# A change to a kernel

A Trainium2 kernel in Tile. Each change is traced through the code before it is run; then its result is given, and at the end why.

## The inputs

From the reference program:

~~~python
D_MODEL = 1024
BATCH = 1
SEQ = 1024
DEPTH = 1
DEC_BATCH = 8
DEC_SEQ = 4
PAST_LEN = 4096
PAGE_SIZE = 128
ATTN_WIDTH = D_MODEL // 2
HEAD_DIM = 64
N_HEADS = ATTN_WIDTH // HEAD_DIM
N_KV_HEADS = 2
GROUP = N_HEADS // N_KV_HEADS
KV_WIDTH = N_KV_HEADS * HEAD_DIM
WINDOW = 128
POOL_WIDTH = D_MODEL - ATTN_WIDTH
POOL_WINDOWS = (2, 4, 8, 16)
N_POOL_GROUPS = len(POOL_WINDOWS)
POOL_GROUP_WIDTH = POOL_WIDTH // N_POOL_GROUPS
POOL_STATE = max(POOL_WINDOWS) - 1
IN_WIDTH = ATTN_WIDTH + 2 * KV_WIDTH + POOL_WIDTH
MIX_WIDTH = ATTN_WIDTH + POOL_WIDTH
D_FF = ((8 * D_MODEL + 3 * 256 - 1) // (3 * 256)) * 256
PLE_DIM = 256
EPS = 1e-6
kernel_name = "hymba_pool_swa_sink_decoder_step"
_drawn_inputs = setup_inputs
def setup_inputs(seed: int = 0) -> dict:
    key = jax.random.key(seed)
    ks = jax.random.split(key, 24)
    f32 = jnp.float32
    def nrm(k, shape, scale):
        return jax.random.normal(k, shape, f32) * scale
    def gain(k, shape):
        return 1.0 + 0.1 * jax.random.normal(k, shape, f32)
    return {
        "x_prompt": nrm(ks[0], (BATCH, SEQ, D_MODEL), 1.0),
        "x_sample": nrm(ks[1], (DEC_BATCH, DEC_SEQ, D_MODEL), 1.0),
        "p_prompt": nrm(ks[2], (DEPTH, BATCH, SEQ, PLE_DIM), 1.0),
        "p_sample": nrm(ks[3], (DEPTH, DEC_BATCH, DEC_SEQ, PLE_DIM), 1.0),
        "cache_k": nrm(ks[4], (DEPTH, DEC_BATCH, WINDOW, N_KV_HEADS, HEAD_DIM), 1.0),
        "cache_v": nrm(ks[5], (DEPTH, DEC_BATCH, WINDOW, N_KV_HEADS, HEAD_DIM), 1.0),
        "state_pool": nrm(ks[6], (DEPTH, DEC_BATCH, POOL_STATE, POOL_WIDTH), 1.0),
        "norm_mix_pre": gain(ks[7], (DEPTH, D_MODEL)),
        "norm_mix_post": gain(ks[8], (DEPTH, D_MODEL)),
        "norm_ffn_pre": gain(ks[9], (DEPTH, D_MODEL)),
        "norm_ffn_post": gain(ks[10], (DEPTH, D_MODEL)),
        "w_in": nrm(ks[11], (DEPTH, D_MODEL, IN_WIDTH), D_MODEL ** -0.5),
        "w_out": nrm(ks[12], (DEPTH, MIX_WIDTH, D_MODEL), MIX_WIDTH ** -0.5),
        "attn_sinks": nrm(ks[13], (DEPTH, N_HEADS), 0.5),
        "w_pool": nrm(ks[14], (DEPTH, N_POOL_GROUPS, POOL_GROUP_WIDTH, POOL_GROUP_WIDTH), POOL_GROUP_WIDTH ** -0.5),
        "pool_scale": gain(ks[15], (DEPTH, POOL_WIDTH)),
        "w_gate": nrm(ks[16], (DEPTH, D_MODEL, D_FF), D_MODEL ** -0.5),
        "w_up": nrm(ks[17], (DEPTH, D_MODEL, D_FF), D_MODEL ** -0.5),
        "w_down": nrm(ks[18], (DEPTH, D_FF, D_MODEL), D_FF ** -0.5),
        "w_ple": nrm(ks[19], (DEPTH, PLE_DIM, D_MODEL), PLE_DIM ** -0.5),
        "w_ple_gate": nrm(ks[20], (DEPTH, D_MODEL, D_MODEL), D_MODEL ** -0.5),
    }
def setup_inputs(seed=0):
    import zlib
    import numpy as np
    out = dict(_drawn_inputs(seed))
    spreads = {}
    factors = {'attn_sinks': 8.0}
    for name, (base, spread) in spreads.items():
        noise = np.random.default_rng([zlib.crc32(name.encode()), seed]).standard_normal(out[name].shape)
        drawn = base * np.exp(spread * noise) if base else spread * noise
        out[name] = __import__('jax').numpy.asarray(drawn.astype(out[name].dtype))
    for name, factor in factors.items():
        out[name] = (out[name] * factor).astype(out[name].dtype)
    return out
~~~

## The kernel

This version passes the check below. Parts that the changes do not touch are left out, as marked.

~~~python
from contextlib import ExitStack
import numpy as np
import concourse.bass as bass
import concourse.tile as tile
from concourse import mybir
from concourse._compat import with_exitstack
from concourse.masks import make_identity
F32 = mybir.dt.float32
F32R = mybir.dt.float32r
AF = mybir.ActivationFunctionType
ALU = mybir.AluOpType
AX = mybir.AxisListType
NOSYNC = mybir.DependencyInfo(mybir.DependencyClass.NoSync, mybir.DependencyReason.DATA)
P = 128
D = 1024
KC = D // P
SEQ = 1024
NDEC, DSEQ = 8, 4
T = SEQ + NDEC * DSEQ
G = 3
N = T // G
NS = (N,) * G
OFF = tuple(N * g for g in range(G + 1))
NX = N
TB = 3
WIN = 128
NB = SEQ // WIN
PW = (2, 4, 8, 16)
PST = 15
FFC = 22
SLAB = 2
NSLAB = FFC // SLAB
QN = T // 4
HN = 2 * QN
PITCH = 320
PARTS = {0: ((1, 0, 0, 352),), 1: ((0, 352, 0, 176), (1, 352, 176, 176)), 2: ((0, 0, 0, 352),)}
FIRST = 14
LOOK = 4
PLE = 256
EPS = 1e-6
NEG = -1.0e30
UPRE = 16
UEXT = PST + DSEQ
ULEN = UPRE + SEQ + NDEC * UEXT
W_PAIRS = 4
W_RAW = 3
ROWS = 11
WARM = 8
A_SLOTS = 28
@with_exitstack
def trunk_kernel(
# ... lines 52 to 70 left out
    ck,
    cv,
    st,
    y_o,
    kp_o,
    vp_o,
    pp_o,
    ks_o,
    vs_o,
    vn_o,
    ps_o,
):
    nc = tc.nc
    te, ve, se, ge = nc.tensor, nc.vector, nc.scalar, nc.gpsimd
    cpool = ctx.enter_context(tc.tile_pool(name="cpool", bufs=1))
    wpool = ctx.enter_context(tc.tile_pool(name="wpool", bufs=1))
    apool = ctx.enter_context(tc.tile_pool(name="apool", bufs=1))
    spool = ctx.enter_context(tc.tile_pool(name="spool", bufs=2))
    singles = ExitStack()
    psum = [singles.enter_context(tc.tile_pool(name="psum", bufs=8, space=bass.MemoryType.PSUM))]
    dpool = ctx.enter_context(tc.tile_pool(name="dpool", bufs=1, space=bass.MemoryType.DRAM))
    cnt = [0]
    def nm(s):
        cnt[0] += 1
        return f"{s}{cnt[0]}"
    def act_tile(shape, dt=F32, s="a"):
        return apool.tile(shape, dt, tag="a", bufs=A_SLOTS, name=nm(s))
    def half(g, dt=F32, s="h"):
        return act_tile([P, 4, NS[g]], dt, s)
    pinned = [False]
    def mt(out, src):
        ins = te.transpose(out, src, ident)
        if pinned[0]:
            tc.keep_in_program_order(ins)
    def mm(*args, **kw):
        ins = te.matmul(*args, **kw)
        if pinned[0]:
            tc.keep_in_program_order(ins)
    def pair():
        return psum[0].tile([P, 2, 512], F32, tag="p", name=nm("b"))
    def bank():
        return psum[0].tile([P, 512], F32, tag="b", name=nm("b"))
    def tmp(n, s="t", dt=F32):
        return spool.tile([P, n], dt, tag="row", bufs=ROWS, name=nm(s), padded_shape=[P, HN])
    def row(s="r"):
        return tmp(HN, s).rearrange("p (i n) -> p i n", n=QN)
    def runs(dt=F32, s="f"):
        return act_tile([P, 4, PITCH], dt, s)[:, :, :QN]
    def by_chunk(a):
        return a.rearrange("p (c i) n -> p c i n", i=2)
    def const(shape, src=None, s="c", dt=F32):
        t = cpool.tile(shape, dt, name=nm(s))
        if src is not None:
            nc.scalar.dma_start(t, src)
        return t
    gn = const([P, 4, KC], gains)
    psc, skp, skd = const([P, 4]), const([P, 8]), const([P, 2])
    ident = const([P, P])
    make_identity(nc, ident)
    ones = const([P, P])
    ge.memset(ones, 1.0)
    mean_r = const([P, P], dt=F32R)
    ge.tensor_scalar(mean_r, ones, 1.0 / D, None, op0=ALU.mult)
    epst = const([P, 1])
    ge.memset(epst, EPS)
    plan = []
    fixed = [False]
    kept = [False]
    def keep(ins):
        if kept[0]:
            tc.keep_in_program_order(ins)
        return ins
    def fix(ins):
        if fixed[0]:
            tc.keep_in_program_order(ins)
    def split(hi, lo, src):
        fix(se.copy(hi, src))
        fix(ve.tensor_tensor(lo, src, hi.bitcast(F32), op=ALU.subtract))
    raws, pairs = {}, {}
    in_a = set()
    queued = []
    def queue(ins):
        if queued and queued[0] is not None:
            tc.add_manual_dep(ins.ins, queued[0], NOSYNC, reason="order of loads")
        if queued:
            queued[0] = ins.ins.name
    def w_load(j):
        if j >= len(plan) or j in raws:
            return
        src, shape = plan[j]
        t = act_tile(shape) if j in in_a else wpool.tile(shape, F32, tag="wr", bufs=W_RAW, name=nm("wr"))
        queue(keep(nc.sync.dma_start(t, src)))
        raws[j] = t
    def w_tile(shape, s):
        return wpool.tile(shape, F32R, tag="wp", bufs=2 * W_PAIRS, name=nm(s))
    def w_split(j, home=None):
        if j >= len(plan) or j in pairs:
            return
        w_load(j)
        shape = plan[j][1]
        hi, lo = (home(shape, F32R) if home else w_tile(shape, s) for s in ("wh", "wl"))
        split(hi, lo, raws[j])
        pairs[j] = (hi, lo)
    def weights(j, ahead=W_PAIRS - 1):
        for i in range(j, j + ahead + 1):
            w_split(i)
            w_load(i + 1)
        return pairs[j]
    def add_plan(src, shape):
        plan.append((src, shape))
        return len(plan) - 1
    U0 = [add_plan(w_in[6 + c], [P, KC, P]) for c in range(4)]
    WK = add_plan(w_in[0], [P, KC, P])
    WV = add_plan(w_in[1], [P, KC, P])
    WQ = [add_plan(w_in[2 + c], [P, KC, P]) for c in range(4)]
    WOP = [add_plan(w_out_a[1, j], [P, 4, 256]) for j in range(2)]
    WOA, WO = [], []
# ... lines 188 to 190 left out
    ITEMS = []
    def item(kind, *js):
        ITEMS.append((kind, js))
        return len(ITEMS) - 1
    def direct_item(src, shape):
        return item("direct", add_plan(src, shape))
    def row_plan(c, i):
        return add_plan(w_gu[c, i], [P, KC, P])
    AHEAD = [(c, (0,)) for c in range(FIRST)]
    AHEAD += [(c, (1,)) for c in range(FIRST)]
    AHEAD += [(c, (0, 1)) for c in range(FIRST, FFC)]
    WA = [item("direct", row_plan(c, 0)) for c, _ in AHEAD]
    WG = []
# ... lines 204 to 207 left out
    SETS = [list(range(i, min(i + 2, NSLAB))) for i in range(0, NSLAB, 2)]
    DOWN = ("P1", "P2", "S2", "S3", "P4", "S1", "S4")
    PLAIN = {"P1": "11", "P2": "12", "P4": "22"}
    DFORM = ("S3", "S1", "S2", "S4")
    OPERAND = {"P1": "B11", "P2": "B21", "P4": "T4", "S2": "T2", "S3": "T3", "S1": "T1", "S4": "B22"}
    WDN = {}
    down_d = [dpool.tile([P, len(ps), 4, 512], F32, name=nm("dd")) for ps in SETS]
    def down_quarter(q, e):
        ps = SETS[e]
        r, c = int(q[1]) - 1, int(q[0]) - 1
        return w_dn[ps[0] : ps[0] + len(ps), c, :, r, :].rearrange("s p n -> p s n")
    for k in DOWN:
        for e, ps in enumerate(SETS):
            if k in PLAIN:
                src = down_quarter(PLAIN[k], e)
            else:
                src = down_d[e][:, :, DFORM.index(k), :]
            WDN[k, e] = direct_item(src, [P, len(ps), 512])
    PAIRS = ((5, 4), (7, 6), (1, 0), (3, 2))
    FORMS = ("S2", "S4", "S3", "S1")
    LATE = ("S4", "S1", "S2", "S3", "P4")
    gate_d = [dpool.tile([P, 4, 2, 512], F32, name=nm("gd")) for _ in range(4)]
# ... lines 230 to 241 left out
    made = {}
    until = [len(WA)]
    def plans(kind, js):
        return () if kind == "loaded" else js[:1] if kind == "half" else js
    def half_tile(j, k):
        t = w_tile([P, KC, P], "w2")
        hl = t[:, 0:4, :], t[:, 4:8, :]
        split(*hl, raws[j][:, k : k + 4, :])
        return hl
    def need(k, ahead=LOOK):
        for i in range(len(made), max(k + 1, min(k + ahead + 1, until[0]))):
            kind, js = ITEMS[i]
            if kind == "loaded":
                made[i] = w_tile([P, 2, 512], "wf")
                queue(nc.sync.dma_start(made[i].bitcast(F32), js[0]))
                continue
            for j in plans(kind, js):
                w_load(j)
            if kind == "direct":
                w_split(js[0], act_tile if i == WE[1] else None)
                made[i] = pairs[js[0]]
            else:
                made[i] = half_tile(*js)
            for kind, js in ITEMS[i + 1 : min(i + 3, until[0])]:
                for j in plans(kind, js):
                    w_load(j)
        return made[k]
    now, dve = [0.0], [0.0]
    chains = []
    share = [0.6]
    def step(ch):
        try:
            load, wait = next(ch[0])
        except StopIteration:
            chains.remove(ch)
            return
        dve[0] = max(dve[0], now[0]) + load / share[0]
        ch[1] = dve[0] + wait
    def turn(n):
        now[0] += n
        for ch in [ch for ch in chains if ch[2]] or list(chains):
            while ch in chains and ch[1] <= now[0]:
                step(ch)
    def chain(steps, wait=0, alone=False):
        chains.append([steps, now[0] + wait, alone])
    def finish(ch_list):
        for ch in ch_list:
            for _ in ch[0]:
                pass
            chains.remove(ch)
    def gemm(ps, ops, start=True, stop=True, onto=False):
        last = len(ops) - 1
        kw = dict(skip_group_check=True) if onto else {}
        start = start and not onto
        for i, (wh, wl, xh, xl) in enumerate(ops):
            mm(ps, wh, xh, start=start and i == 0, stop=False, **kw)
            mm(ps, wh, xl, start=False, stop=False, **kw)
            mm(ps, wl, xh, start=False, stop=stop and i == last, **kw)
            turn(3 * ps.shape[-1] / N)
    def ops8(w, xs):
        wh, wl = w
        return [
            (wh[:, k, :], wl[:, k, :], xs[k // 4][0][:, k % 4, :], xs[k // 4][1][:, k % 4, :])
            for k in range(KC)
        ]
    ordered = [True]
    def order(ins):
        if ordered[0]:
            tc.keep_in_program_order(ins)
    summed = []
    def rstd_steps(acc, wait=8, refine=10):
        n = acc.shape[1]
        hl = [tmp(n, "hl", F32R) for _ in range(2)]
        order(se.copy(hl[0], acc))
        order(ve.tensor_tensor(hl[1], acc, hl[0].bitcast(F32), op=ALU.subtract))
        summed.append(n)
        yield 4, wait
        if n == HN:
            ps = pair()[:, :, :QN]
            two = [ps[:, i, :] for i in range(2)]
        else:
            ps = bank()[:, :n]
            two = [ps]
        m = n // len(two)
        for i, v in enumerate(two):
            for h in range(2):
                mm(v, mean_r, hl[h][:, i * m : (i + 1) * m], start=h == 0, stop=h == 1)
        sq, low = tmp(n, "sq"), tmp(n, "lw")
        def like_ps(a):
            return a.rearrange("p (i n) -> p i n", n=m) if len(two) > 1 else a
        order(se.activation(like_ps(acc), ps, AF.Abs_reciprocal_sqrt, bias=epst))
        order(se.activation(sq, acc, AF.Square))
        order(se.activation(low, acc, AF.Identity, scale=-0.5))
        yield 0, refine
        order(ve.scalar_tensor_tensor(like_ps(sq), ps, epst, like_ps(sq), op0=ALU.add, op1=ALU.mult))
        order(ve.scalar_tensor_tensor(acc, sq, 3.0, low, op0=ALU.subtract, op1=ALU.mult))
        return acc
    def acc_tile(g):
        return tmp(NS[g], "acc")
    def sum_halves(sqs, g, pin=lambda ins: ins):
        a, b = sqs
        add = pin(ve.tensor_tensor(a, a, b, op=ALU.add))
        if g == 1:
            order(add)
        pin(ve.tensor_tensor(a[:, 0:2, :], a[:, 0:2, :], a[:, 2:4, :], op=ALU.add))
        acc = acc_tile(g)
        pin(ve.tensor_tensor(acc, a[:, 0, :], a[:, 1, :], op=ALU.add))
        return acc
    def bc4(r):
        return r.unsqueeze(1).to_broadcast([P, 4, r.shape[1]])
    def load(dst, src):
        tc.keep_in_program_order(nc.sync.dma_start(dst, src))
    tc.keep_in_program_order(se.activation(const([P, 1]), epst, AF.Abs_reciprocal_sqrt))
    warm = bank()
    for _ in range(WARM):
        te.matmul(warm[:, :P], ones, ones, start=True, stop=True)
    xr = {}
    def x_load(g, h, n=1):
        xr[g, h] = half(g, s="xr")
        for c in range(0, 4, 4 // n):
            cs = slice(c, c + 4 // n)
            k = slice(4 * h + c, 4 * h + c + 4 // n)
            load(xr[g, h][:, cs, :], x[:, k, OFF[g] : OFF[g + 1]])
    xs, acc1, r1 = [[None] * 2 for _ in range(G)], [None] * G, [None] * G
    def x_operand(g, h, behind=False):
        t = xr[g, h]
        hi, lo = half(g, F32R), half(g, F32R)
        for c in range(4):
            gc = gn[:, 0, 4 * h + c : 4 * h + c + 1]
            fix(se.activation(hi[:, c, :], t[:, c, :], AF.Identity, scale=gc))
            ins = ve.scalar_tensor_tensor(
                lo[:, c, :], t[:, c, :], gc, hi[:, c, :].bitcast(F32), op0=ALU.mult, op1=ALU.subtract
            )
            (order if behind else fix)(ins)
        xs[g][h] = hi, lo
    def x_squares(g):
        sqs = [xr[g, h] for h in range(2)]
        for t in sqs:
            fix(se.activation(t, t, AF.Square))
        acc1[g] = sum_halves(sqs, g)
    def u_load(c, h):
        j = U0[c]
        if h == 0:
            shape = plan[j][1]
            raws[j] = act_tile(shape) if c == 3 else wpool.tile(shape, F32, tag="wr", bufs=W_RAW, name=nm("wr"))
        load(raws[j][:, 4 * h : 4 * h + 4, :], plan[j][0][:, 4 * h : 4 * h + 4, :])
    def u_split(c, h):
        j = U0[c]
        if h == 0:
            pairs[j] = w_tile(plan[j][1], "wh"), w_tile(plan[j][1], "wl")
        split(*(t[:, 4 * h : 4 * h + 4, :] for t in pairs[j]), raws[j][:, 4 * h : 4 * h + 4, :])
    u_load(0, 0)
    x_load(0, 0, 2)
    for c in range(1, 4):
        u_load(c, 0)
    x_load(0, 1)
    for c in range(2):
        u_load(c, 1)
    x_load(1, 0)
    for c in range(2, 4):
        u_load(c, 1)
    x_load(1, 1)
    fixed[0] = True
    u_split(0, 0)
    x_operand(0, 0)
# ... lines 407 to 409 left out
    for c in range(2):
        u_split(c, 1)
    x_load(2, 0)
    x_operand(1, 0)
    for c in range(2, 4):
        u_split(c, 1)
    x_squares(0)
    fixed[0] = False
    x_operand(1, 1)
    x_load(2, 1)
    for dst, src in ((psc, pscale), (skp, sink_p), (skd, sink_d)):
        load(dst, src)
    wpl = wpool.tile([P, 4, P], F32, tag="wr", bufs=W_RAW, name="wpl")
    nc.sync.dma_start(wpl, w_pool)
    mixp, mixa = [None] * G, [None] * G
    def mix_tiles(g):
        return half(g, F32R, "mh"), half(g, F32R, "ml")
# ... lines 427 to 433 left out
    nc.scalar.dma_start(pfx, pfix)
    nc.sync.dma_start(stt, st)
    def toks(a, g):
        lo, hi = UPRE + OFF[g], UPRE + min(SEQ, OFF[g + 1])
        parts = [(a[:, lo:hi], slice(0, hi - lo))]
        if hi - lo < NS[g]:
            d = a[:, UPRE + SEQ : ULEN].rearrange("p (b t) -> p b t", t=UEXT)
            parts.append((d[:, :, PST:], slice(hi - lo, NS[g])))
        return parts
    def like(a, v):
        return a.rearrange("p (b t) -> p b t", t=DSEQ) if len(v.shape) == 3 else a
    us, ups = [], {}
    for c in range(4):
# ... lines 447 to 449 left out
    def u_decode(c):
        return us[c][:, UPRE + SEQ : ULEN].rearrange("p (b t) -> p b t", t=UEXT)
    def u_prod(c, g, h):
        if h == 0:
            ups[c, g] = bank()
        ps = ups[c, g][:, : NS[g]]
        wh, wl = pairs[U0[c]]
        xh, xl = xs[g][h]
        if g:
            for k in range(4):
                mm(ps, wh[:, 4 * h + k, :], xh[:, k, :], start=h == 0 and k == 0, stop=False)
                mm(ps, wh[:, 4 * h + k, :], xl[:, k, :], start=False, stop=False)
                mm(ps, wl[:, 4 * h + k, :], xh[:, k, :], start=False, stop=h == 1 and k == 3)
            return
        for k in range(4):
            mm(ps, wh[:, 4 * h + k, :], xh[:, k, :], start=h == 0 and k == 0, stop=False)
            mm(ps, wh[:, 4 * h + k, :], xl[:, k, :], start=False, stop=False)
        for k in range(4):
            mm(ps, wl[:, 4 * h + k, :], xh[:, k, :], start=False, stop=h == 1 and k == 3)
    def u_evict(c, g):
        for v, cols in toks(us[c], g):
            ve.tensor_tensor(v, like(ups[c, g][:, cols], v), like(r1[g][:, cols], v), op=ALU.mult)
    def u_norm(steps, g):
        try:
            next(steps)
        except StopIteration as e:
            r1[g] = e.value
    pinned[0] = True
    norms = [None] * G
    norms[0] = rstd_steps(acc1[0])
# ... lines 480 to 484 left out
    u_norm(norms[0], 0)
    x_operand(2, 0, behind=True)
    u_norm(norms[0], 0)
    x_squares(1)
    ordered[0] = False
    for c in range(4):
        u_evict(c, 0)
# ... lines 492 to 502 left out
    for c in range(4):
        u_evict(c, 1)
        se.copy(u_decode(c)[:, :, 0:PST], stt[:, c])
    split(wplh, wpll, wpl)
    norms[2] = rstd_steps(acc1[2])
# ... lines 508 to 538 left out
    def u_mix(c):
        for g in range(G):
            ps = bank()
            hi, lo = mixp[g][0][:, c, :], mixp[g][1][:, c, :]
            gemm(ps[:, : NS[g]], [(wplh[:, c, :], wpll[:, c, :], hi, lo)])
            gc = psc[:, c : c + 1]
            se.activation(hi, ps[:, : NS[g]], AF.Identity, scale=gc)
            ve.scalar_tensor_tensor(lo, ps[:, : NS[g]], gc, hi.bitcast(F32), op0=ALU.mult, op1=ALU.subtract)
# ... lines 547 to 562 left out
    kT, vT, qT = qkv[0], qkv[1], qkv[2:]
    pinned[0] = False
    misc = act_tile([P, 6, P])
    qd, am, vdec = misc[:, 0, :], misc[:, 1:5, :], misc[: NDEC * DSEQ, 5, :]
    QS = P + DSEQ
# ... lines 568 to 579 left out
    for h in range(2):
        ps = bank()
# ... lines 582 to 584 left out
        four = ps.rearrange("p (b c) -> p b c", c=P)
        se.copy(vtok[:, 4 * h : 4 * h + 4, :], four)
        se.copy(vmix[0:64, 4 * h : 4 * h + 4, :], four[0:64])
        n = 4 - h
        se.copy(vmix[64:P, 4 * h + 1 : 4 * h + 1 + n, :], four[64:P, :n])
    ps = bank()
    te.transpose(ps[: NDEC * DSEQ, :P], vT[:, SEQ:], ident)
    se.copy(vdec, ps[: NDEC * DSEQ, :P])
    def put(o, lo_tok, n):
        v = o[:, : 4 * n].rearrange("p (c t) -> p c t", t=n)
        at = lo_tok
        while at < lo_tok + n:
# ... lines 597 to 602 left out
            dst = slice(at - OFF[g], at - OFF[g] + m)
            se.copy(hi[:, :, dst], src)
            ve.tensor_tensor(lo[:, :, dst], src, hi[:, :, dst].bitcast(F32), op=ALU.subtract)
            at += m
    def softmax(t, nh, scale, sk, nsk):
        mx = spool.tile([P, nh], F32, tag="mx", name=nm("mx"))
        ve.tensor_reduce(mx, t, axis=AX.X, op=ALU.max)
        nmx = spool.tile([P, nh], F32, tag="nmx", name=nm("nmx"))
        ve.scalar_tensor_tensor(nmx, mx, -scale, nsk, op0=ALU.mult, op1=ALU.min)
        es = spool.tile([P, nh], F32, tag="es", name=nm("es"))
        ve.tensor_tensor(es, sk, nmx, op=ALU.add)
        se.activation(es, es, AF.Exp)
        sm = spool.tile([P, nh], F32, tag="sm", name=nm("sm"))
        for c in range(nh):
            se.activation(
                t[:, c, :], t[:, c, :], AF.Exp, bias=nmx[:, c : c + 1], scale=scale, accum_out=sm[:, c : c + 1]
            )
        ve.tensor_tensor(sm, sm, es, op=ALU.add)
        ve.reciprocal(sm, sm)
        nk = t.shape[2]
        ge.tensor_tensor(t, t, sm.unsqueeze(2).to_broadcast([P, nh, nk]), op=ALU.mult)
    def m4(i, n=4):
        return am[:, i, :].unsqueeze(1).to_broadcast([P, n, WIN])
    def v4(a):
        return a.rearrange("p (c k) -> p c k", k=WIN)
    def scores(b):
# ... lines 629 to 633 left out
        for c in range(4):
            for kv in range(2):
                rows = slice(64 * kv, 64 * kv + 64)
                at = (c % per) * w * WIN
                mm(
                    both[kv][c // per][:, at : at + w * WIN],
                    qT[c][rows, b * WIN : (b + 1) * WIN],
                    kT[rows, first : first + w * WIN],
                    start=True,
                    stop=True,
                )
        for kv in range(2):
            tk = t[:, 4 * kv : 4 * kv + 4, :]
            if b:
                for i in range(2):
                    two = both[kv][i].rearrange("p (c w k) -> p c w k", w=2, k=WIN)
                    th = tk[:, 2 * i : 2 * i + 2, :]
                    se.copy(th, two[:, :, 0, :])
                    ve.copy_predicated(th, m4(0, 2).bitcast(mybir.dt.int32), two[:, :, 1, :])
            else:
# ... lines 654 to 671 left out
    def values(b, parts):
        ptx, pty = parts
        heads = [(slice(64 * kv, 64 * kv + 64), slice(4 * kv, 4 * kv + 4)) for kv in range(2)]
        if not b:
            o = bank()
            for cols, hs in heads:
                mm(o[cols, :], vtok[:, b, cols], ptx[:, hs, :], start=True, stop=True)
            put(o, 0, WIN)
            return
        os2 = [bank() for _ in range(2)]
        halves = [slice(0, 64), slice(64, P)]
        for cols, hs in heads:
            for o, qs in zip(os2, halves):
                mm(o[cols, :256], vmix[:, b, cols], ptx[:, hs, qs], start=True, stop=False)
        for kv, (cols, hs) in enumerate(heads):
            for i in range(2):
                lo = (i + kv) % 2
                qs = halves[lo]
                mm(os2[lo][cols, :256], vtok[qs, b - 1 + lo, cols], pty[qs, hs, qs], start=False, stop=True)
        for o, qs in zip(os2, halves):
            put(o, b * WIN + qs.start, 64)
    ckt = act_tile([P, NDEC, WIN])
    cvt = act_tile([P, NDEC, P])
    NK = WIN + NDEC * DSEQ
# ... lines 696 to 699 left out
    def dscores():
        t = act_tile([P, 2, NK])
        kvs = [(kv, slice(64 * kv, 64 * kv + 64), bank()) for kv in range(2)]
        for b in range(NDEC):
            for _, rows, ps in kvs:
                mm(ps[:, :WIN], qm[rows, b * P : (b + 1) * P], ckt[rows, b, :], start=b == 0, stop=b == NDEC - 1)
        for _, rows, ps in kvs:
            mm(ps[:, WIN:NK], qd[rows], kT[rows, SEQ:], start=True, stop=True)
        for kv, _, ps in kvs:
            ve.tensor_tensor(t[:, kv, :], ps[:, :NK], dmt[:, kv, :], op=ALU.add)
        softmax(t, 2, 0.125, skd, nskd)
        return t
    def dturned(t):
        pt = act_tile([P, 4, P])
        ps = bank()
        for kv in range(2):
            mt(ps[:, kv * P : (kv + 1) * P], t[:, kv, :WIN])
            mt(ps[: NDEC * DSEQ, (2 + kv) * P : (3 + kv) * P], t[:, kv, WIN:])
        two = ps.rearrange("p (k r) -> p k r", r=P)
        ve.tensor_copy(pt[:, 0:2, :], two[:, 0:2, :])
        ve.tensor_copy(pt[: NDEC * DSEQ, 2:4, :], two[: NDEC * DSEQ, 2:4, :])
        return pt
    def dvalues(pt, o):
        heads = [slice(64 * kv, 64 * kv + 64) for kv in range(2)]
        for kv, cols in enumerate(heads):
            mm(o[cols, :P], vdec[:, cols], pt[: NDEC * DSEQ, 2 + kv, :], start=True, stop=False)
        by_b = lambda a: a.rearrange("p (c b j) -> p c b j", c=4, j=DSEQ)
        for b in range(NDEC):
            for kv, cols in enumerate(heads):
                mm(
                    by_b(o[cols, :P])[:, :, b, :],
                    cvt[:, b, cols],
                    by_b(pt[:, kv, :])[:, :, b, :],
                    start=False,
                    stop=b == NDEC - 1,
                )
    def out_pool(m, g):
        wh, wl = weights(WOP[m // 2], 1)
        cols = slice((m % 2) * P, (m % 2 + 1) * P)
        ps = bank()
        hi, lo = mixp[g]
        gemm(ps[:, : NS[g]], [(wh[:, k, cols], wl[:, k, cols], hi[:, k, :], lo[:, k, :]) for k in range(4)])
        se.copy(ys[g][0][:, m, :], ps[:, : NS[g]])
    acc = [acc_tile(g) for g in range(G)]
    def squares_into(acc_g, src, first):
        if first:
            se.activation(acc_g, src, AF.Square)
        else:
            sq = tmp(src.shape[-1], "sq")
            se.activation(sq, src, AF.Square)
            ve.tensor_tensor(acc_g, acc_g, sq, op=ALU.add)
    def out_attn(m, g):
        wh, wl = weights(WOA[g != 2][m // 2], 1)
        cols = slice((m % 2) * P, (m % 2 + 1) * P)
        ps = bank()
        hi, lo = mixa[g]
        gemm(ps[:, : NS[g]], [(wh[:, k, cols], wl[:, k, cols], hi[:, k, :], lo[:, k, :]) for k in range(4)])
        yv = ys[g][0][:, m, :]
        ve.tensor_tensor(yv, yv, ps[:, : NS[g]], op=ALU.add)
        squares_into(acc[g], yv, m == 0)
        se.activation(yv, yv, AF.Identity, scale=gn[:, 1, m : m + 1])
    def out_proj(m, g):
        w = weights(WO[g != 2][m], 0)
        ps = bank()
        if ys[g][1] is None:
            ys[g][1] = half(g, s="y")
        gemm(ps[:, : NS[g]], ops8(w, [mixa[g], mixp[g]]))
        se.activation(ys[g][1][:, m - 4, :], ps[:, : NS[g]], AF.Identity, scale=gn[:, 1, m : m + 1])
        squares_into(acc[g], ps[:, : NS[g]], False)
    fill = [(out_pool, m, g) for m in range(4) for g in (2, 0, 1)]
    fill += [(out_attn, m, 2) for m in range(4)] + [(out_proj, m, 2) for m in range(4, KC)]
    def filler(n):
        for _ in range(n):
            if fill:
                f, *at = fill.pop(0)
                f(*at)
    blocks = [5, 6, 7, 0, 1, 2, 3, 4]
    pinned[0] = True
    td = dscores()
    t = scores(blocks[0])
# ... lines 780 to 789 left out
    for a, b in zip(blocks, blocks[1:] + [None]):
# ... lines 791 to 795 left out
        t = t2
    filler(len(fill))
    nc.scalar.dma_start(pp_o, ppo)
    nc.scalar.dma_start(ps_o, pso)
# ... lines 800 to 809 left out
    x1d = [[dpool.tile([P, 4, HN], F32, name=nm("x1d")) for _ in range(2)] for _ in range(2)]
# ... lines 811 to 858 left out
        def sums(out, a, b):
            for t in range(2):
                ve.tensor_tensor(out[t], a[t], b[t], op=ALU.subtract)
        def keep(key, src):
            to[key] = [[runs(F32R, "fh") for _ in range(2)] for _ in range(2)]
            for t in range(2):
                split(to[key][0][t], to[key][1][t], src[t])
# ... lines 866 to 878 left out
    def operand(key, i=None):
        while (key not in fx) if i is None else ((key, i) not in ready):
            step(chains[0])
        return fx[key]
    pinned[0] = True
    chain(ffn_steps(2), 16, alone=True)
    for m in range(4):
        for g in (1, 0):
# ... lines 887 to 889 left out
    for m in range(4, KC):
        out_proj(m, 1)
    chain(ffn_steps(1), 19, alone=True)
    for m in range(4, KC):
        out_proj(m, 0)
        need(0, m - 4)
    chain(ffn_steps(0), 19)
    share[0] = 0.6
    spilled = {}
    evens = []
    def stage(key, pair_, src):
        spilled[key, pair_] = dpool.tile([P, 2, QN], F32, name=nm("xd"))
        keep(nc.sync.dma_start(spilled[key, pair_], src))
    def chunk_put(c, h0, h1):
        def sub(out, a, b):
            keep(ve.tensor_tensor(out, a, b, op=ALU.subtract))
        pair_, slot = c // SLAB, c % SLAB
        if slot == 0:
            stage("B11", pair_, h0)
            yield
            t1 = row("t1")
            sub(t1, h1, h0)
            stage("T1", pair_, t1)
            evens[:] = t1, h1
            return
        t1, b12 = evens
        stage("B21", pair_, h0)
        stage("B22", pair_, h1)
        yield
        t2, t4 = row("t2"), row("t4")
        sub(t2, h1, t1)
        stage("T2", pair_, t2)
        sub(t4, h0, t2)
        stage("T4", pair_, t4)
        sub(b12, h1, b12)
        stage("T3", pair_, b12)
    def quarter_sums(a1, a2):
        a11, a12, a21, a22 = a1[:, 0:4, :], a1[:, 4:8, :], a2[:, 0:4, :], a2[:, 4:8, :]
        for out, a, b, op in (
            (a22, a21, a22, ALU.add),
            (a21, a11, a21, ALU.subtract),
            (a11, a22, a11, ALU.subtract),
            (a12, a12, a11, ALU.subtract),
        ):
            keep(ge.tensor_tensor(out, a, b, op=op))
    w_forms = {}
    def w_raws(c):
        if c < FFC:
            for j in WG[c]:
                w_load(j)
    def w_half(c):
        if c < FFC:
            w_forms[c] = {"P4": half_tile(WG[c][1], 4)}
    def w_split2(c, i):
        if c < FFC:
            hl = w_tile([P, KC, P], "sh"), w_tile([P, KC, P], "sl")
            split(*hl, raws[WG[c][i]])
            for h, k in enumerate((("S2", "S4"), ("S3", "S1"))[i]):
                w_forms[c][k] = quarter(hl, h)
    def ops4(w, x, i):
        at = [(k // 2, 2 * (k % 2) + i) for k in range(4)]
        return [
            (w[0][:, k, :], w[1][:, k, :], x[0][t][:, j, :], x[1][t][:, j, :]) for k, (t, j) in enumerate(at)
        ]
    def product(w, x, onto=None):
        ps = pair()[:, :, :QN] if onto is None else onto
        for i in range(2):
            gemm(ps[:, i, :], ops4(w, x, i), onto=onto is not None)
        return ps
    def add(out, a, b, op=ALU.add):
        keep(ve.tensor_tensor(out, a, b, op=op))
    def quarter(w, h):
        return tuple(t[:, 4 * h : 4 * h + 4, :] for t in w)
    p_d = [dpool.tile([P, 2, 2, QN], F32, name=nm("pd")) for _ in range(FFC)]
    second = []
    lag = [0]
    def ahead(w, c, i):
        lag[0] += 1
        while len(second) > (4 if lag[0] < 5 else 1):
            second.pop(0)()
        wg = need(w)
        ps = bank()[:, :QN]
        gemm(ps, ops4(quarter(wg, 0), operand("B11", i), i))
        st = row("st")
        se.copy(st[:, 0, :], ps)
        def rest():
            gemm(ps, ops4(quarter(wg, 1), operand("B21", i), i), onto=True)
            se.copy(st[:, 1, :], ps)
            nc.sync.dma_start(p_d[c][:, :, i, :], st)
        second.append(rest)
    parts = {}
    def part_load(c):
        if c < FFC:
            parts[c] = act_tile([P, 2, 2, QN], s="p")
            keep(nc.sync.dma_start(parts[c], p_d[c]))
    sums = []
    def sums_on(n=1):
        if not sums:
            sums.append(down_sums())
        for _ in range(n):
            next(sums[0], None)
    unput = []
    flow = {}
    def chunk(c):
        kept[0] = fixed[0] = True
        p = parts.pop(c)
        p1, c11 = p[:, 0], p[:, 1]
        w = w_forms.pop(c)
        w_raws(c + 2)
        part_load(c + 1)
        if c + 1 < FFC:
            quarter_sums(*(raws[j] for j in WG[c + 1]))
        put = iter(())
        if unput:
            last, h0, h1, c12 = unput.pop()
            keep(se.activation(c12, c12, AF.Silu))
        keep(se.activation(c11, c11, AF.Silu))
        s2 = product(w["S2"], operand("T2"))
        if c:
            add(h1, h1, c12, ALU.mult)
            put = chunk_put(last, h0, h1)
            next(put, None)
        add(p1, p1, s2)
        sums_on(2 + c % 2)
        for _ in put:
            pass
        u4 = row("u4")
        add(u4, p1, product(w["S4"], operand("B22")))
        u3 = row("u3")
        add(u3, p1, product(w["S3"], operand("T3")))
        if c == FFC - 2:
            sums_on(4 * NSLAB)
        if c == FFC - 1:
            need(WDN["P1", 0], 0)
        w_split2(c + 1, 0)
        c21 = row("c21")
        add(c21, u3, product(w["P4"], operand("T4")))
        add(c21, c21, c11, ALU.mult)
        if c == FFC - 1:
            for n in range(2):
                x_split(n)
        w_split2(c + 1, 1)
        w_half(c + 2)
        if c == FFC - 1:
            x_split(2)
        p5 = product(w["S1"], operand("T1"))
        add(u3, u3, p5)
        add(u4, u4, p5)
        unput.append((c, c21, u3, u4))
        if c == FFC - 1:
            keep(se.activation(u4, u4, AF.Silu))
            add(u3, u3, u4, ALU.mult)
            for _ in chunk_put(c, c21, u3):
                pass
        kept[0] = fixed[0] = False
    os_ = [[None] * 2 for _ in range(2)]
    x2 = [[None] * 2 for _ in range(2)]
    x2d = [[dpool.tile([P, 4, HN], F32, name=nm("x2d")) for _ in range(2)] for _ in range(2)]
    pls = [None] * 2
    acc3 = [None] * 2
    def by_row(a):
        return a.rearrange("p (i n) -> p i n", n=QN)
    def half_squares(o):
        sqs = [runs(s="sq") for _ in range(2)]
        for sq, y in zip(sqs, o):
            se.activation(sq, y, AF.Square)
        add(sqs[0], sqs[0], sqs[1])
        return sqs[0]
    def folded(b, sq):
        acc3[b] = tmp(HN, "acc")
        add(by_row(acc3[b]), sq[:, 0:2, :], sq[:, 2:4, :])
    def ple_operand(b):
        hi, lo = runs(F32R, "pl"), runs(F32R, "pl")
        for k in range(2):
            pr = row("pr")
            nc.sync.dma_start(pr, by_row(p[:, k, HN * b : HN * (b + 1)]))
            v = slice(2 * k, 2 * k + 2)
            split(hi[:, v, :], lo[:, v, :], pr)
        pls[b] = hi, lo
    def x2_load(b, h):
        x2[b][h] = [runs(s="x2") for _ in range(2)]
        for t in range(2):
            src = x1d[b][h][:, 2 * t : 2 * t + 2, :].rearrange("p c (i n) -> p (c i) n", n=QN)
            nc.sync.dma_start(x2[b][h][t], src)
    def x2_make(b, h, t, r):
        y, xt = os_[b][h][t], x2[b][h][t]
        for j in range(2):
            m = 4 * h + 2 * t + j
            v = y[:, 2 * j : 2 * j + 2, :]
            ve.scalar_tensor_tensor(v, v, gn[:, 3, m : m + 1], by_row(r), op0=ALU.mult, op1=ALU.mult)
        add(xt, xt, y)
        dst = x2d[b][h][:, 2 * t : 2 * t + 2, :].rearrange("p c (i n) -> p (c i) n", n=QN)
        nc.sync.dma_start(dst, xt)
    def operand_tiles(key):
        e7[key] = [[runs(F32R, "eh") for _ in range(2)] for _ in range(2)]
    def operand_split(key, t, src):
        split(e7[key][0][t], e7[key][1][t], src)
# ... lines 1087 to 1103 left out
        def slab(s):
            if s < NSLAB:
                for c in range(2):
                    t = act_tile([P, 2, 512], s="ds")
                    keep(nc.sync.dma_start(t, w_dn[s, c]))
                    held.append(t)
        held = []
# ... lines 1111 to 1133 left out
    def x_get(upto):
        for n in range(len(DOWN) * NSLAB):
            if n <= upto:
                x_load(n)
                x_split(n)
    def x_load(n):
        if n not in got:
            k, c = DOWN[n // NSLAB], n % NSLAB
            got[n] = runs(F32R, "xo")
            queue(keep(nc.sync.dma_start(got[n][:, 2:4, :].bitcast(F32), spilled[OPERAND[k], c])))
    def x_split(n):
        if n not in halved:
            t = got[n]
            halved.add(n)
            split(t[:, 0:2, :], t[:, 2:4, :], t[:, 2:4, :].bitcast(F32))
            xops[n] = t
    def down(k, banks, onto=False, ends=None, order_=(0, 1, 2, 3), behind=None, far=6, groups=((0,), (1,), (2,), (3,), (4, 5))):
        n0 = DOWN.index(k) * NSLAB
        for es in groups:
            ops = []
            for e in es:
                for i, c in enumerate(SETS[e]):
                    x_get(n0 + c + far)
                wh, wl = need(WDN[k, e], 2)
                for i, c in enumerate(SETS[e]):
                    ops.append((c, wh[:, i, :], wl[:, i, :], xops.pop(n0 + c)))
            for j in order_:
                cols = slice(j * P, (j + 1) * P)
                if banks[j] is None:
                    banks[j] = pair()[:, :, :QN]
                for c, wh, wl, t in ops:
                    for q in range(2):
                        gemm(
                            banks[j][:, q, :],
                            [(wh[:, cols], wl[:, cols], t[:, q, :], t[:, 2 + q, :])],
                            c == 0,
                            c == NSLAB - 1,
                            onto=onto,
                        )
                if 5 in es:
                    ends(j, banks[j])
                if behind:
                    behind(es[0], j)
    def out_half():
        return [runs(s="o") for _ in range(2)]
    def at_j(o, j):
        return o[j // 2][:, 2 * (j % 2) : 2 * (j % 2) + 2, :]
    for n, (w, (c, qs)) in enumerate(zip(WA, AHEAD)):
        for i in qs:
            ahead(w, c, i)
        if n == len(WA) - 4:
            w_raws(0)
        if n == len(WA) - 3:
            w_half(0)
            quarter_sums(*(raws[j] for j in WG[0]))
        if n == len(WA) - 2:
            w_raws(1)
    w_split2(0, 0)
    part_load(0)
    while second:
        second.pop(0)()
    w_split2(0, 1)
    w_half(1)
    singles.close()
    psum[0] = ctx.enter_context(tc.tile_pool(name="pairs", bufs=4, space=bass.MemoryType.PSUM))
    for c in range(FFC):
        if c == FFC - 1:
            until[0] = len(ITEMS)
            w_load(plans(*ITEMS[WDN["P1", 0]])[0])
            for n in range(6):
                x_load(n)
        chunk(c)
    share[0] = 0.5
    queued[:] = [None]
    gates_at = [0]
    gates = (x for n in range(4) for x in gate_sums(n))
    def gates_on(e, j):
        gates_at[0] += j == 3
        if j == 3 and gates_at[0] > 2:
            next(gates, None)
    def squares_end(o, b):
        def end(v):
            sq = row("sq")
            se.activation(sq, v, AF.Square)
            add(by_row(acc3[b]), by_row(acc3[b]), sq)
        return end
    u = out_half()
    banks = [None] * 4
    down("P1", banks, ends=lambda j, ps: se.copy(at_j(u, j), ps), behind=gates_on)
    os_[0][0] = c11 = out_half()
    down("P2", banks, onto=True, ends=lambda j, ps: se.copy(at_j(c11, j), ps), behind=gates_on)
    folded(0, half_squares(c11))
    down("S2", [None] * 4, ends=lambda j, ps: add(at_j(u, j), at_j(u, j), ps), behind=gates_on)
    u3 = out_half()
    down("S3", [None] * 4, ends=lambda j, ps: add(at_j(u3, j), at_j(u, j), ps), behind=gates_on)
    ple_operand(0)
    os_[0][1] = c21 = out_half()
    def c21_end(j, ps):
        v = at_j(c21, j)
        add(v, at_j(u3, j), ps)
        squares_end(c21, 0)(v)
    down("P4", [None] * 4, ends=c21_end, far=4, behind=gates_on)
    for _ in gates:
        pass
    for h in range(2):
        x2_load(0, h)
    norm = rstd_steps(acc3[0])
    se.activation(tmp(1), epst, AF.Abs_reciprocal_sqrt)
    ordered[0] = True
    next(norm)
    def alpha_steps(r):
        for h in range(2):
            operand_tiles(f"B{h + 1}1")
            for t in range(2):
                x2_make(0, h, t, r)
                yield 34, 0
                operand_split(f"B{h + 1}1", t, x2[0][h][t])
                yield 16, 0
    def norm_behind(e, j):
        if e == 0 and j == 1:
            next(norm)
        if e == 0 and j == 2:
            try:
                next(norm)
            except StopIteration as x:
                ordered[0] = False
                chain(alpha_steps(x.value), 0)
    def s1_end(j, ps):
        for o in (u3, u):
            add(at_j(o, j), at_j(o, j), ps)
    down("S1", [None] * 4, ends=s1_end, behind=norm_behind, far=4, groups=((0, 1), (2,), (3,), (4, 5)))
    os_[1] = [u, u3]
    folded(1, half_squares(u3))
    def u_end(j, ps):
        if chains:
            finish(list(chains))
        v = at_j(u, j)
        add(v, v, ps)
        squares_end(u, 1)(v)
    down("S4", [None] * 4, ends=u_end, far=4)
    def embed(w, m, b):
        ph, pl = pls[b]
        wh, wl = need(w, 2)
        cols = slice((m % 4) * P, (m % 4 + 1) * P)
        pp = pair()[:, :, :QN]
        for i in range(2):
            gemm(pp[:, i, :], [(wh[:, k, cols], wl[:, k, cols], ph[:, 2 * k + i, :], pl[:, 2 * k + i, :]) for k in range(2)])
        return pp
    def x2_row(m, b):
        t = row("xm")
        nc.sync.dma_start(t, by_row(x2d[b][m // 4][:, m % 4, :]))
        return t
    WHOLE = ((slice(0, 2), slice(0, QN)),)
    PIECES = ((slice(0, 1), slice(0, QN)), (slice(1, 2), slice(0, QN // 2)), (slice(1, 2), slice(QN // 2, QN)))
    def ple_end(gate, xm, pp, m, b, pieces=WHOLE, onto=None):
        sg = row("sg")
        for at in pieces:
            at = (slice(None), *at)
            g = gate[at] if pieces is WHOLE else gate[at[1].start][:, at[2]].unsqueeze(1)
            if onto is not None:
                add(onto[at], onto[at], g)
                g = onto[at]
            se.activation(sg[at], g, AF.Sigmoid)
        for at in pieces:
            at = (slice(None), *at)
            add(sg[at], sg[at], pp[at], ALU.mult)
            add(sg[at], sg[at], xm[at])
            dst = by_row(y_o[:, m, HN * b : HN * (b + 1)])
            nc.sync.dma_start(dst[at], sg[at])
    def two_rows(s):
        t = runs(s=s)
        return t[:, 0:2, :], t[:, 2:4, :]
    def beta_steps():
        norm = rstd_steps(acc3[1])
        next(norm)
        yield
        next(norm)
        try:
            next(norm)
        except StopIteration as e:
            r = e.value
        for h in (1, 0):
            x2_load(1, h)
        x2_make(1, 1, 0, r)
        operand_tiles("B22")
        operand_split("B22", 0, x2[1][1][0])
        yield
        x2_make(1, 1, 1, r)
        operand_split("B22", 1, x2[1][1][1])
        yield
        (b11, b21), (b12, b22) = x2
        for t in range(2):
            x2_make(1, 0, t, r)
            add(b11[t], b12[t], b11[t], ALU.subtract)
            yield
        for t in range(2):
            add(b12[t], b22[t], b12[t], ALU.subtract)
        yield
        operand_tiles("T1")
        for t in range(2):
            operand_split("T1", t, b11[t])
            yield
        for t in range(2):
            add(b22[t], b22[t], b11[t], ALU.subtract)
        ple_operand(1)
        yield
        operand_tiles("T2")
        for t in range(2):
            operand_split("T2", t, b22[t])
            yield
        operand_tiles("T3")
        for t in range(2):
            operand_split("T3", t, b12[t])
        yield
        for t in range(2):
            add(b21[t], b21[t], b22[t], ALU.subtract)
        yield
        operand_tiles("T4")
        for t in range(2):
            operand_split("T4", t, b21[t])
            yield
    beta = beta_steps()
    def on(n=1):
        for _ in range(n):
            next(beta, None)
    on()
    u2 = {}
    for a, _ in PAIRS:
        ps = product(need(W1[a][0], 6), e7["B11"])
        if a in (5, 1):
            both = two_rows("p1")
        u2[a] = both[a in (7, 3)]
        se.copy(u2[a], ps)
        xm = x2_row(a, 0)
        pp = embed(WE[a // 4], a, 0)
        on()
        product(need(W1[a][1], 6), e7["B21"], ps)
        ple_end(ps, xm, pp, a, 0)
        on()
    c12, p5 = {}, {}
    for k in LATE:
        for g in range(2):
            for i in range(2):
                a, b = PAIRS[2 * g + i]
                w = need(W2[k, a], 5)
                if k != "P4":
                    w = [w[:, h].rearrange("p (k n) -> p k n", n=P) for h in range(2)]
                last = k == LATE[-1] and g == i == 1
                key = {"S4": "B22", "P4": "T4"}.get(k, "T" + k[1])
                if last:
                    ps = [pair()[:, h, :QN] for h in range(2)]
                    for h in range(2):
                        gemm(ps[h], ops4(w, e7[key], h))
                else:
                    ps = product(w, e7[key])
                if k == "S4":
                    if i == 0:
                        both = two_rows("c12")
                    c12[a] = both[i]
                    se.copy(c12[a], ps)
                elif k == "S1":
                    if i == 0:
                        both = two_rows("p5")
                    p5[a] = both[i]
                    se.copy(p5[a], ps)
                    add(c12[a], c12[a], ps)
                elif k == "S2":
# ... lines 1401 to 1409 left out
                else:
# ... lines 1411 to 1413 left out
                    else:
                        pp = embed(WE[b // 4], b, 0)
                    if g == 1 and i == 0:
                        late_pp = embed(WE[PAIRS[3][1] // 4], PAIRS[3][1], 0)
                    ple_end(ps, xm, pp, b, 0, onto=u2[a], pieces=PIECES if last else WHOLE)
                on()
    on(20)
TOKENS = np.r_[2 * N : T, N : N + N // 2, 0:N, N + N // 2 : 2 * N]
_OUTS = [
# ... lines 1423 to 1431 left out
def _layout(i):
# ... lines 1433 to 1439 left out
    tiles = lambda w: w.reshape(w.shape[0] // P, P, w.shape[1] // P, P).transpose(2, 1, 0, 3)
# ... lines 1441 to 1450 left out
    out = {
# ... lines 1452 to 1469 left out
        "cv": i["cache_v"][0].reshape(NDEC, WIN, P).transpose(1, 0, 2),
        "st": i["state_pool"][0].reshape(NDEC, PST, 4, P).transpose(3, 2, 0, 1),
    }
    return {k: np.ascontiguousarray(v) for k, v in out.items()}
def kernel(**inputs):
    import concourse.bacc as _bacc
    from concourse.bass_utils import run_bass_kernel_spmd as _run
    nc = _bacc.Bacc("TRN2", target_bir_lowering=False, num_devices=1, dynamic_dma_scratch_size=1024)
    arrays, args = {}, []
    for name, a in _layout(inputs).items():
        arrays[f"in_{name}_dram"] = a
        args.append(nc.dram_tensor(f"in_{name}_dram", a.shape, mybir.dt.from_np(a.dtype), kind="ExternalInput").ap())
    for name, shape in _OUTS:
        args.append(nc.dram_tensor(f"out_{name}_dram", shape, F32, kind="ExternalOutput").ap())
# ... lines 1484 to 1501 left out
~~~

## The check

Each version is built for the chip and then run in the instruction-level simulator with its race detector on. The run must end, and the outputs must be finite and agree with the reference within bounds. A version can fail by a data race, a semaphore race, a deadlock, NaN or inf, wrong values, a read of memory that it has not written, or a refusal by the build. The simulator fills memory that was never written with NaN and refuses most reads of bytes that still belong to an earlier tile. Tile gives a tile its slot at its first write; tiles of one tag take their slots in the order in which the code first writes them, while other ready work may be reordered; a deadlock over slots is found when the kernel is built. The race detector takes semaphore waits and drains, with what follows from them, as order. Queue order serves between TensorE's matmuls and transposes, except in the row-tile case below; on another engine it does not order a compute instruction's write after an earlier compute instruction's read, whatever the distance. It also counts as data races, when nothing orders them, two engines on one PSUM bank and 32-partition quadrant, reads included; two matmuls from different row tiles of one tiling mode into one bank and quadrant; and two Pool instructions in which different Q7 cores both read or both write the same 16 partitions, the cores being counted from each operand's start partition. A wait on an engine's compute instruction covers its earlier compute instructions. Most reads of SBUF or PSUM bytes last written under another tensor's name are refused, padding included.

## Change 1, to the kernel above

~~~diff
--- before.py
+++ after.py
@@ -971,10 +971,10 @@
         ps = bank()[:, :QN]
         gemm(ps, ops4(quarter(wg, 0), operand("B11", i), i))
         st = row("st")
-        se.copy(st[:, 0, :], ps)
+        fix(se.copy(st[:, 0, :], ps))
         def rest():
             gemm(ps, ops4(quarter(wg, 1), operand("B21", i), i), onto=True)
-            se.copy(st[:, 1, :], ps)
+            fix(se.copy(st[:, 1, :], ps))
             nc.sync.dma_start(p_d[c][:, :, i, :], st)
         second.append(rest)
     parts = {}
@@ -1037,6 +1037,8 @@
         add(u4, u4, p5)
         unput.append((c, c21, u3, u4))
         if c == FFC - 1:
+            need(WDN["P1", 1], 0)
+            x_split(3)
             keep(se.activation(u4, u4, AF.Silu))
             add(u3, u3, u4, ALU.mult)
             for _ in chunk_put(c, c21, u3):
@@ -1174,35 +1176,53 @@
                     ends(j, banks[j])
                 if behind:
                     behind(es[0], j)
+            if es[-1] == 1:
+                kept[0] = fixed[0] = False
     def out_half():
         return [runs(s="o") for _ in range(2)]
     def at_j(o, j):
         return o[j // 2][:, 2 * (j % 2) : 2 * (j % 2) + 2, :]
     for n, (w, (c, qs)) in enumerate(zip(WA, AHEAD)):
+        left = len(WA) - n
+        if left == 5:
+            finish(list(chains))
+            fixed[0] = True
         for i in qs:
             ahead(w, c, i)
-        if n == len(WA) - 4:
+            if left == 1 and i == 0:
+                w_split2(0, 0)
+        if left == 5:
             w_raws(0)
-        if n == len(WA) - 3:
+        if left == 4:
             w_half(0)
             quarter_sums(*(raws[j] for j in WG[0]))
-        if n == len(WA) - 2:
+        if left == 3:
             w_raws(1)
-    w_split2(0, 0)
-    part_load(0)
+            part_load(0)
+        if left == 2:
+            w_half(1)
+    w_split2(0, 1)
     while second:
         second.pop(0)()
-    w_split2(0, 1)
-    w_half(1)
+    fixed[0] = False
     singles.close()
     psum[0] = ctx.enter_context(tc.tile_pool(name="pairs", bufs=4, space=bass.MemoryType.PSUM))
+    pair()
     for c in range(FFC):
         if c == FFC - 1:
             until[0] = len(ITEMS)
-            w_load(plans(*ITEMS[WDN["P1", 0]])[0])
-            for n in range(6):
+            dn = [plans(*ITEMS[WDN["P1", e]])[0] for e in range(3)]
+            kept[0] = True
+            w_load(dn[0])
+            for n in range(4):
                 x_load(n)
+            w_load(dn[1])
+            for n in range(4, 6):
+                x_load(n)
+            w_load(dn[2])
+            kept[0] = False
         chunk(c)
+    kept[0] = fixed[0] = True
     share[0] = 0.5
     queued[:] = [None]
     gates_at = [0]
~~~

### Trace

1. The diff, hunk by hunk.
   - `ahead`/`rest`: both `se.copy(st[...], ps)` go through `fix`. Touches ACT order, "row" tiles and one PSUM bank per call.
   - `chunk(FFC-1)`: adds `need(WDN["P1", 1], 0)` and `x_split(3)`. Touches "wp", "wr" and "a".
   - `down`: clears `kept`/`fixed` after a group whose last set is 1.
   - AHEAD loop: at `left == 5`, `finish(list(chains))` and `fixed[0] = True`. `w_raws`, `w_half(0)`, `quarter_sums`, `w_raws(1)`, `part_load(0)`, `w_half(1)` and both `w_split2` calls move earlier. `fixed` is cleared after the loop.
   - A bare `pair()` in the new PSUM pool.
   - Last trip: kept loads of three down weights and six operands. `kept = fixed = True` afterwards.

2. Loop numbers. `AHEAD` has 14 + 14 + 8 = 36 entries, so `len(WA)` is 36 and `until[0]` is 36. `left == 5` means n = 31, an entry with `qs = (0, 1)`. Items 28 to 35 each make two `ahead` calls.

3. Is `fixed` seen by the weight splits? `need` calls `w_split(js[0], ...)` for "direct" items, and that calls `split(hi, lo, raws[j])`, whose two instructions go through `fix`. From n = 31 any split made by `need` is therefore pinned among the kept ACT and DVE instructions. Before the change these splits were free here.

4. Which items does `need` still make at n = 31? Its range is `range(len(made), max(k + 1, min(k + ahead + 1, until[0])))` with `LOOK = 4`. The earlier `need(0, m - 4)` makes items 0 to 3 by m = 7. Then `need(0)` makes item 4, and in general `need(n)` makes n + 4. At n = 30 the bound is min(35, 36) = 35, so item 34 is the last made. At n = 31 the bound is 36, so item 35 is made in this call, with `fixed[0]` already true.

5. Slots for item 35. `w_tile` uses tag "wp" with `bufs=2 * W_PAIRS`, which is 8 slots. A row item takes two tiles, hi and lo, so there are four pairs. First writes of a tag follow code order, so pairs 31, 32, 33 and 34 are written before pair 35 and hold all eight slots. Pair 35's `se.copy(hi, src)` can start only when a tile of pairs 31 to 34 is released. The earliest candidate is pair 31.

6. What releases pair 31? Its readers are the first gemm of calls (31,0) and (31,1), which uses `quarter(wg, 0)`, and the gemm in each `rest`, which uses `quarter(wg, 1)`. Both halves are slices of the same hi and lo tiles. Hence the `rest` gemm of (31,0) must run before either tile is free.

7. What does that `rest` gemm wait on? It is `gemm(ps, ..., onto=True)`, adding into the bank that `fix(se.copy(st[:, 0, :], ps))` reads. Tile tracks this write after read: the matmuls may not write `ps` until ACT has copied the first partial sum. The PSUM page of the Trainium skill allows a synchronised read in the middle of a group, and the wait here is that synchronisation.

8. Where does that copy stand on ACT? `ahead` runs `wg = need(w)` first, then the gemm, then `fix(se.copy(st[:, 0, :], ps))`. Both the hi copy of pair 35 and this copy are pinned on ACT, with the hi copy first. The st copy cannot pass it.

9. Closing the chain. The hi copy of 35 waits for pair 31's release; that waits for the `rest` gemm of (31,0); that waits for the st copy of (31,0); that is pinned behind the hi copy of 35. Could another slot open? Pair 30's slots went to pair 34. Pairs 32 to 34 are first read in later calls, and their `rest` gemms wait on st copies pinned later still. Could the cycle have existed before? There neither the split nor the st copy was pinned, so the scheduler could place the copy ahead of the split.

10. Could an earlier step have split 35 ahead of time? `w_split` returns early only for `j in pairs`. `weights(j, 0)` in `out_proj` splits j and only loads j + 1, and `weights(..., 1)` reaches one plan further, not row 35. `ffn_steps` and lines 887 to 889 are left out; the printed `need` calls use only small look-ahead.

11. Is `w_half(0)` at n = 32 a second case? It needs a slot from pair 32, whose `rest` gemms for (32,0) and (32,1) are emitted in the calls of 33. Their st copies of index 0 are already ahead on ACT, and PE does not need later ACT work to reach them. With eight banks the first gemm of (33,0) finds one. That one closes.

12. `w_split2(0, 0)` inside n = 35 comes after `w_half(0)` has created `w_forms[0]`, and its raws were requested at n = 31. `part_load(0)` at n = 33 reads `p_d[0]`, written by calls of entries n = 0 and n = 14, emitted long before. `quarter_sums` still follows `w_half(0)`, so that half is split before its raw bytes are changed in place.

13. The bare `pair()` writes nothing. A slot is given at first write, so it takes none on the printed rules. It cannot be read either, since its result is dropped.

14. Last trip: `need(WDN["P1", 1], 0)` follows `need(WDN["P1", 0], 0)`, and `x_split(3)` finds `got[3]` loaded by `range(4)`. `x_get` later skips it through `halved`. No unwritten operand appears there. `down_sums` is left out, so its slot use is not judged.

15. Weighing. Steps 4 to 9 give a cycle that does not depend on timing: eight "wp" slots held by pairs 31 to 34, a pinned split of pair 35, and a pinned st copy behind it on which pair 31's release depends. It is met in the AHEAD loop, before the later edits. The forecast is a deadlock over slots, found while the kernel is built. The remaining doubt is in the left-out lines and in how strongly the pin binds.

Verdict before the run: it deadlocks (chance of passing: 14 in 100).

### Result

The version deadlocked.

~~~text
DeadlockException: Deadlock detected!
Tile fh718_4314 (needed by I-4318, InstTensorTensor from kernel.py::148) is waiting for a slot of tag 'a' of pool 'apool' (bufs=28); all of that tag's slots are held by fh480_2945, fh481_2946, fh482_2947, fh483_2948, fh484_2971, fh485_2972, fh486_2973, fh487_2974, fh693_4216, fh694_4217, fh695_4218, fh696_4219, fh703_4287, fh704_4288, fh705_4289, fh706_4290, fh707_4295, fh708_4296, fh709_4297, fh710_4298, fh711_4303, fh712_4304, fh713_4305, fh714_4306, fh715_4311, fh716_4312, fh717_4313, fr456_2809.
Tile wh719_4333 (needed by I-4335, InstTensorCopy from kernel.py::147) is waiting for a slot of tag 'wp' of pool 'wpool' (bufs=8); all of that tag's slots are held by wh674_4060, wh679_4095, wh686_4161, wh697_4235, wl675_4061, wl680_4096, wl687_4162, wl698_4236.
If the tiles on a line above must be live at the same time, raise bufs= for their tag or give some of them another tag.
  line 1504, in kernel: with tile.TileContext(nc) as tc:
~~~

## Trying a fix

Steps 4 to 9 found the cycle behind the tag 'wp' line: wh719 is the hi tile of item 35, and wh674 with wl675 is pair 31. The tag 'a' line shows a wait that leads to the same end. Tile fh718 finds 27 other operand tiles and fr456, likely its own source, in the 28 slots, so it waits for the last B11 read, in call (35,1). The raws of w_raws(0) and w_raws(1) likely share tag 'a' and come behind fh718, so the pinned w_half(0) at n = 32 would block the later st copies. A repair must pin nothing before item 35 is split, and no raw-dependent split before the st copies that call (35,1) needs. For w_half(1), four B11 slots may not reach the fifth tile, so it goes behind the last st copy of the AHEAD loop.

~~~diff
--- before.py
+++ after.py
@@ -1187,4 +1187,5 @@
         if left == 5:
             finish(list(chains))
+        if left == 4:
             fixed[0] = True
         for i in qs:
@@ -1194,12 +1195,11 @@
         if left == 5:
             w_raws(0)
-        if left == 4:
-            w_half(0)
-            quarter_sums(*(raws[j] for j in WG[0]))
         if left == 3:
             w_raws(1)
             part_load(0)
         if left == 2:
-            w_half(1)
+            w_half(0)
+            quarter_sums(*(raws[j] for j in WG[0]))
+    w_half(1)
     w_split2(0, 1)
     while second:
~~~

Item 35 is split with fixed[0] still false, so the st copies of item 31 can pass it and free its pair. When w_half(0) is pinned, every st copy that call (35,1) needs stands ahead on ACT; B11's four tiles then serve fh718 and the raws of chunk 0 that share tag 'a', at most three slots. The 'wp' tiles follow from pairs 32 to 34. The remaining risk is the left-out use of tag 'a' and the pinned loads and splits of the last trip, which the first fault hid. Chance of passing: 70 in 100.

The patched version passed the check.

The run confirms that the patched version builds and passes; it was not run on a chip. The patch cures the fault and gives up the pins on item 35's split and on the st copies emitted at n = 31, and the early places of `w_half(0)` and `w_half(1)`; `w_half(0)` now stands one entry later than before the change. "pin nothing before item 35 is split" asks too much: the cycle on tag 'wp' needs the st copy pinned behind item 35's split. The shared tag of the raws is a guess at left-out lines, and so is the count of slots that B11's tiles leave. The patch made the moves of the two halves together with the later start of the pins, so the run does not show that the moves are needed.

## Why change 1 failed

The rule that decides comes from the code and the message: a tile waits for a slot of its tag, and pinned instructions keep their order. This cycle needs the copy on which the release depends to be pinned behind the copy that fills the slot. Before the change neither copy was pinned, so the scheduler could run the st copy first. The patched version keeps `finish(list(chains))` at `left == 5`, but it also leaves item 35's split unpinned, so its pass does not show that the wait on tag `a` is a consequence.

On a chip. The build stops while the instructions are being ordered, so no program exists and nothing reaches a chip.

The trace in hindsight. Steps 4 to 9 decided it and hold. Step 10 is false in one word: `w_split` returns early not only for `j in pairs` but also for `j >= len(plan)`, which row 35 does not meet. Step 1 named `finish(list(chains))`, but no later step counted the tiles it fills, so the wait on tag `a` was unforeseen. Step 10 rested partly on left-out lines, and wh719, numbered directly after fh718, supports that item 35 was made there. The doubt in step 15 about how strongly the pin binds is settled. Step 11 did not ask when the raws of `w_half(0)` arrive, so its conclusion "That one closes" is not shown; the placement of that call under the pins at n = 32 was never run to the end, because the patched version moves that call. The last trip of step 14 stands unchanged in the patched version and passed with it.

To carry over. When a change pins copies that fill a pool's tiles together with copies on which the release of its tiles depends, list the pinned order and check that no filling copy stands ahead of a pinned instruction on which its own slot's release depends, from the iteration where pinning starts to the one where it ends.
